# A change to a kernel

A Trainium2 kernel in Tile. Each change is traced through the code before it is run; then its result is given, and at the end why.

## The inputs

From the reference program:

~~~python
D_MODEL = 2048
BATCH = 1
SEQ = 256
DEPTH = 1
D_MIX = D_MODEL
D_RWKV = D_MIX // 2
D_CONV = D_MIX - D_RWKV
HEAD_DIM = 64
N_HEADS = D_RWKV // HEAD_DIM
DECAY_RANK = 64
ICLR_RANK = 64
VMIX_RANK = 32
GATE_RANK = 160
CONV_WIDTH = 31
D_FF = 4 * D_MODEL
D_PLE = 256
RMS_EPS = 1e-6
GN_EPS = 64e-5
LN_EPS = 1e-5
RWKV_COLS = 3 * D_RWKV + DECAY_RANK + ICLR_RANK + GATE_RANK
D_IN = RWKV_COLS + 2 * D_CONV
kernel_name = "hybrid_rwkv7_conformer_conv_block"
_first_inputs = setup_inputs
_narrow_inputs = setup_inputs
~~~

The reference program's inputs, by name, type and shape:

~~~text
x: float32 [1, 256, 2048]
p: float32 [1, 1, 256, 256]
norm_mix_pre: float32 [1, 2048]
norm_mix_post: float32 [1, 2048]
norm_mlp_pre: float32 [1, 2048]
norm_mlp_post: float32 [1, 2048]
w_in: float32 [1, 2048, 5408]
w_in_vmix: float32 [0, 2048, 32]
mu_shift: float32 [1, 3360]
mu_shift_vmix: float32 [0, 32]
w0: float32 [1, 1024]
w_decay_up: float32 [1, 64, 1024]
a0: float32 [1, 1024]
w_iclr_up: float32 [1, 64, 1024]
v0: float32 [0, 1024]
w_vmix_up: float32 [0, 32, 1024]
w_gate_up: float32 [1, 160, 1024]
k_k: float32 [1, 1024]
k_a: float32 [1, 1024]
r_k: float32 [1, 16, 64]
gn_gain: float32 [1, 1024]
gn_bias: float32 [1, 1024]
dw_w: float32 [1, 31, 1024]
dw_b: float32 [1, 1024]
conv_ln_gain: float32 [1, 1024]
conv_ln_bias: float32 [1, 1024]
w_out: float32 [1, 2048, 2048]
w_up: float32 [1, 2048, 8192]
w_down: float32 [1, 8192, 2048]
w_ple: float32 [1, 256, 2048]
norm_ple: float32 [1, 2048]
w_ple_gate: float32 [1, 2048, 2048]
~~~

## The kernel

This version passes the check below. Parts that the changes do not touch are left out, as marked.

~~~python
import math
from contextlib import ExitStack
import numpy as np
import concourse.bass as bass
import concourse.tile as tile
from concourse import mybir
from concourse._compat import with_exitstack
F32 = mybir.dt.float32
F32R = mybir.dt.float32r
I32 = mybir.dt.int32
AF = mybir.ActivationFunctionType
ALU = mybir.AluOpType
P = 128
T = 256
D = 2048
KT = D // P
NP = 8
C = 64
NC = T // C
# ... lines 20 to 26 left out
V8 = ["mu_r", "mu_k", "mu_v", "w0", "a0", "k_k", "k_a", "r_k", "gn_gain", "gn_bias",
# ... lines 28 to 45 left out
NEARLY, NFIRST, LASTD, LASTG = 2, 4, 14, 14
YG = [1, 3]
# ... lines 48 to 51 left out
LAT = {("PE", "ACT"): 230, ("PE", "DVE"): 230, ("ACT", "DVE"): 150, ("ACT", "POOL"): 180,
       ("ACT", "PE"): 420, ("DVE", "PE"): 420, ("POOL", "PE"): 420, ("DVE", "POOL"): 180,
       ("DVE", "ACT"): 150, ("POOL", "DVE"): 100, ("POOL", "ACT"): 100,
       ("DVE", "DVE"): 127, ("ACT", "ACT"): 143, ("POOL", "POOL"): 102}
PS_TAGS = ("acc", "wk", "inv", "seq", "psy", "pb")
# ... lines 57 to 65 left out
class Take:
    def __init__(self, tag, uses=1):
        self.tag, self.uses = tag, uses
class Plan:
    def __init__(self, nc, tc):
        self.nc, self.tc = nc, tc
        self.clock = dict(PE=0.0, DVE=0.0, ACT=0.0, POOL=0.0, SP=0.0)
# ... lines 73 to 82 left out
    def static(self, tag, tiles):
        self.free.setdefault(tag, []).extend((0.0, (lambda t=t: t)) for t in tiles)
    def spawn(self, gen, prio):
        self.n += 1
        task = [prio, self.n, gen, None, True]
        self.tasks.append(task)
# ... lines 89 to 97 left out
    def try_takes(self):
        moved = True
        while moved:
            moved = False
            for task in sorted(self.tasks, key=lambda t: (t[0], t[1])):
                r = task[3]
                if isinstance(r, Wait):
# ... lines 105 to 134 left out
    def run(self, until=None):
        while self.tasks:
# ... lines 137 to 140 left out
            for task in self.tasks:
# ... lines 142 to 149 left out
                cand.append((best[0], task[0], task[1], best, task))
# ... lines 151 to 159 left out
    def issue(self, task, best):
# ... lines 161 to 182 left out
        for b in op.rel:
            b.uses -= 1
            b.end = max(b.end, en)
            if b.uses == 0:
                self.free[b.tag].append((b.end, b.make))
        self.advance(task, None)
    def dma_in(self, dst, src, nbytes, W, rel=(), R=()):
        return Op([("DMA", nbytes / 360.0, lambda: self.nc.sync.dma_start(dst, src), None, 0)], R, W, rel)
# ... lines 191 to 193 left out
    def tt(self, engs, out, a, b, op, n, R, W, rel=()):
        nc = self.nc
        dve = 150 + 1.042 * n + (0 if self.from_psum(R) or n < 128 else PORT)
        alts = []
        for e in engs:
            pen = self.dvepen if e == "DVE" and "POOL" in engs else 0
            if isinstance(e, tuple):
                e, pen = e
            if e == "DVE":
                alts.append((e, dve, lambda: nc.vector.tensor_tensor(out=out, in0=a, in1=b, op=op), None, pen))
            else:
                alts.append((e, 220 + 2.27 * n, lambda: nc.gpsimd.tensor_tensor(out=out, in0=a, in1=b, op=op), None, pen))
        return Op(alts, R, W, rel)
    def stt(self, out, a, s, b, op0, op1, n, R, W, rel=()):
        return Op([("DVE", 210 + 1.042 * n + (0 if self.from_psum(R) or n < 128 else PORT), lambda: self.nc.vector.scalar_tensor_tensor(
            out=out, in0=a, scalar=s, in1=b, op0=op0, op1=op1), None, 0)], R, W, rel)
    def ts(self, engs, out, a, s1, s2, op0, op1, n, R, W, rel=()):
# ... lines 211 to 214 left out
        for e in engs:
            if e == "DVE":
                alts.append((e, 200 + 0.52 * n + (0 if n < 128 else PORT), lambda: self.nc.vector.tensor_scalar(**kw), None,
                             self.dvepen if "POOL" in engs else 0))
            else:
                alts.append((e, 220 + 2.2 * n, lambda: self.nc.gpsimd.tensor_scalar(**kw), None, 0))
        return Op(alts, R, W, rel)
    def act(self, out, a, func, n, R, W, rel=(), bias=None, scale=None, accum=None):
# ... lines 223 to 228 left out
        if func is None:
            return Op([("ACT", c, lambda: self.nc.scalar.copy(out, a), None, 0)], R, W, rel)
        return Op([("ACT", c, lambda: self.nc.scalar.activation(out, a, func, **kw), func, 0)], R, W, rel)
    def copy(self, engs, out, a, n, R, W, rel=()):
        alts = []
        for e in engs:
            if e == "DVE":
                alts.append((e, 155 + 1.042 * n, lambda: self.nc.vector.tensor_copy(out, a), None, 0))
            elif e == "ACT":
                alts.append((e, 150 + 0.835 * n, lambda: self.nc.scalar.copy(out, a), None, 0))
            else:
                alts.append((e, 119 + 3.336 * n, lambda: self.nc.gpsimd.tensor_copy(out, a), None, 0))
        return Op(alts, R, W, rel)
    def memset(self, t, v, W, n=64):
        return Op([("POOL", 36 + 0.9 * n, lambda: self.nc.gpsimd.memset(t, v), None, 0)], (), W)
    def vec(self, c, fn, R, W, rel=()):
        return Op([("DVE", c + 90, fn, None, 0)], R, W, rel)
    def pe(self, c, fn, R, W, rel=()):
        return Op([("PE", c, fn, None, 0)], R, W, rel)
def fp32_mm(m, n):
    return max(2 * m / 1.2 + 4, 4 * (n / 2.4 + 0.5))
class Wait:
    def __init__(self, cond):
        self.cond = cond
# ... lines 253 to 256 left out
class OutTile:
    def __init__(self, where, cols, X, ks, evict, one, tag):
        self.where, self.cols, self.X, self.ks, self.evict, self.one, self.tag = where, cols, X, ks, evict, one, tag
@with_exitstack
def decoder_block(ctx: ExitStack, tc: tile.TileContext, x, p, w_in, w_gd, w_out, w_up, w_down,
                  w_ple, w_gate, w_wa, w_gup, w_cv, vecs, fconst, iconst, out):
    nc = tc.nc
    PSUM = bass.MemoryType.PSUM
    pl = Plan(nc, tc)
    Q = 4
    DP = ("DVE", "POOL")
    PD = ("POOL", "DVE")
# ... lines 269 to 288 left out
    ident = fc[:, 0:P]
    ones = fc[:, P:2 * P]
    bones = fc[:, 2 * P:3 * P]
    mask_ar = fc[:, 3 * P:4 * P]
# ... lines 293 to 296 left out
    def vec(name, j, n=1, rows=P):
        o = VOFF[name] + j
        return vt[:rows, o:o + n]
# ... lines 300 to 304 left out
    H = (slice(0, 64), slice(64, 128))
    def ck(t):
        return t.rearrange("p (c t) -> p c t", c=NC)
    units, tiles = [], []
    wbias = [0.0]
    xch, wch = [0], [0]
    def dma_stream():
        i = 0
        while True:
            yield Wait(lambda: i < len(units))
            u = units[i]
            W = yield Take("W", u.nk // Q)
            st = u.nk // u.chunks
            for c in range(u.chunks):
                if i < Q:
                    yield Wait(lambda: xch[0] >= 2 * i + (c + 1) // 2)
# ... lines 321 to 326 left out
    def split_stream():
        i = 0
        while True:
            yield Wait(lambda: i < len(units) and units[i].W is not None)
            u = units[i]
            for q in range(u.nk // Q):
# ... lines 333 to 337 left out
                yield pl.copy(["ACT", "DVE"] if i < Q else ["ACT"], h, s, n, [(u, q)], [wh])
                yield pl.tt([("DVE", wbias[0] if i >= Q else 0), "POOL"], l, s, h.bitcast(F32), ALU.subtract, n,
# ... lines 340 to 342 left out
    def tile_task(d, acc):
        n, cols = len(d.ks), d.cols
        yield Wait(lambda: d.X() is not None)
        X = d.X()
        for i, k in enumerate(d.ks):
            u, kw = d.where(i)
            q, o = kw // Q, kw % Q
            yield Wait(lambda: q in u.parts)
            wh, wl = u.parts[q]
            h, l = wh.t[:, o, :cols], wl.t[:, o, :cols]
            xk = X.t[:, k, :, :]
# ... lines 354 to 367 left out
            yield pl.pe(358 if d.one else 351, fn, [wh, wl, (X, k)], [acc], rel + ([X] if i == n - 1 else []))
        pl.spawn(d.evict(acc), 1.2)
    def tile_stream():
        i = 0
        while True:
            yield Wait(lambda: i < len(tiles))
# ... lines 374 to 380 left out
    def split_x(src, R, X, k, scale=None, rel=()):
        hi, lo = X.t[:, k, 0, :], X.t[:, k, 1, :]
        if scale is None:
            yield pl.act(hi, src, None, T, R, [(X, k, 0)])
            yield pl.tt(DP, lo, src, hi.bitcast(F32), ALU.subtract, T, R + [(X, k, 0)], [(X, k)], rel)
        else:
            yield pl.act(hi, src, AF.Identity, T, R, [(X, k, 0)], scale=scale)
            yield pl.stt(lo, src, scale, hi.bitcast(F32), ALU.mult, ALU.subtract, T,
                         R + [(X, k, 0)], [(X, k)], rel)
    def rstd_bcast(tok_ap, R, eps, tag, res, scale, rel=(), early=None):
        st = yield Take("st")
        yield pl.act(st.t, tok_ap, AF.Sqrt, 2, R, [st], rel, bias=bias_cache[eps], scale=scale)
        yield pl.vec(80, lambda: nc.vector.reciprocal(st.t, st.t), [st], [st])
        ps = yield Take(tag, 1 + (early is not None) * NEARLY)
        yield pl.pe(220, lambda: [nc.tensor.transpose(ps.t[:, h * P:(h + 1) * P], st.t[:, h:h + 1].to_broadcast([P, P]), ident)
                                  for h in range(2)],
                    [st, "fc"], [ps], [st])
        seen = []
        if early is not None:
            early(ps, seen)
            yield Wait(lambda: len(seen) == NEARLY)
        yield pl.act(res.t, ps.t[:, :T], None, T, [ps] + seen, [res], [ps])
    def rms_rstd(ss, R, eps, tag, res, early=None):
        ps = yield Take(tag)
        yield pl.pe(440, lambda: [nc.tensor.matmul(ps.t[:, h:h + 1], ss.t[:, h * P:(h + 1) * P], ones[:, 0:1],
                                                   start=True, stop=True) for h in range(2)],
                    R + ["fc"], [ps], [ss])
        yield from rstd_bcast(ps.t[:, 0:2], [ps], eps, tag, res, 1.0 / D, [ps], early)
    def sumsq(items, ss, W, engs=PD):
        for n, (src, R) in enumerate(items):
            last = n == len(items) - 1
            if n == 0:
                yield pl.act(ss.t, src, AF.Square, T, R, [ss])
            else:
                sq = yield Take("sqt")
                yield pl.act(sq.t, src, AF.Square, T, R, [sq])
                yield pl.tt(engs, ss.t, ss.t, sq.t, ALU.add, T, [ss, sq], [ss] + ([W] if last else []), [sq])
    S = {}
    pa = ExitStack()
    ca = pa.enter_context(tc.tile_pool(name="ca", bufs=1))
    tp = pa.enter_context(tc.tile_pool(name="tp", bufs=1))
    ps_wk = pa.enter_context(tc.tile_pool(name="ps_wk", bufs=2, space=PSUM))
    ps_inv = pa.enter_context(tc.tile_pool(name="ps_inv", bufs=2, space=PSUM))
    ps_seq = pa.enter_context(tc.tile_pool(name="ps_seq", bufs=1, space=PSUM))
    ps_y = pa.enter_context(tc.tile_pool(name="ps_y", bufs=1, space=PSUM))
    reg(ps_wk, "wk", 2, [P, 2 * T])
    reg(ps_inv, "inv", 2, [P, 2 * T])
    reg(ps_seq, "seq", 1, [P, 2 * T])
    reg(ps_y, "psy", 1, [P, 2 * T])
    for tag, cnt, shape in (
# ... lines 431 to 438 stand in the diff
            ("gup", 1, [P, 2, P]), ("gt", 1, [P, T]), ("u", 2, [P, 3 + T]), ("cw", 1, [P, 4, 8, 32])):
        reg(tp, tag, cnt, shape)
    for tag, cnt, shape in (("udh", 1, [P, NC, 8]), ("udl", 1, [P, NC, 8]), ("E", 2, [P, NC, 8, 8]), ("gh", 1, [P, 2, P]), ("gl", 1, [P, P])):
        reg(tp, tag, cnt, shape, F32R)
    ic = ca.tile([P, 2, C], I32, name="ic")
    b8r = ca.tile([P, P], F32R, name="b8r")
    omu = ca.tile([P, 27], F32, name="omu")
    warm = ca.tile([P, 1], F32, name="warm")
    omka = ca.tile([P, NP], F32, name="omka")
    ones1k = ca.tile([P, P], F32, name="ones1k")
    wa = ca.tile([P, T], F32, name="wa")
    gd = ca.tile([P, 2, T], F32, name="gd")
    gdh = ca.tile([P, 2, T], F32R, name="gdh")
    gdl = ca.tile([P, T], F32R, name="gdl")
    csum = ca.tile([P, T], F32, name="csum")
# ... lines 454 to 459 stand in the diff
        return t.rearrange("p (c t) -> p c t", c=NC)
    def setup():
        yield pl.dma_in(vt, vecs, P * NV * 4, ["vt"])
        pl.spawn(dma_stream(), 0.5)
        xr = yield Take("mac", 2 * KT)
        xhl = yield Take("hl", 43)
        S["xr"], S["xhl"] = xr, xhl
        for g in range(8):
            yield Wait(lambda: wch[0] >= 4 * (g // 2) + 1 + 2 * (g % 2))
            yield pl.dma_in(xr.t[:, 2 * g:2 * g + 2, :], x[:, 2 * g:2 * g + 2, :], P * 2 * T * 4,
                            [(xr, 2 * g), (xr, 2 * g + 1)])
# ... lines 471 to 482 stand in the diff
        ps = yield Take("wk")
        z = rbst[0].rearrange("p c h t -> p (c h t)")
        for n in range(WARM):
            yield pl.pe(860, lambda: nc.tensor.matmul(ps.t[:, :T], z[:, :P], z[:, T:], start=True, stop=True),
                        [rbst[0].name], [ps], [ps] if n == WARM - 1 else [])
        yield pl.ts(["DVE"], omu[:, 0:24], vec("mu_r", 0, 24), -1.0, 1.0, ALU.mult, ALU.add, 24, ["vt"], [("omu", 0)])
        yield pl.ts(["DVE"], omu[:, 24:27], vec("mu_wa", 0, 3), -1.0, 1.0, ALU.mult, ALU.add, 3, ["vt"], ["omu"])
        yield pl.copy(["DVE"], b8r, bones8, P, ["fc"], ["b8r"])
        yield pl.ts(["DVE"], omka, vec("k_a", 0, 8), -1.0, 1.0, ALU.mult, ALU.add, 8, ["vt"], ["omka"])
        yield pl.ts(["DVE"], ones1k, ones, 1.0 / 1024, None, ALU.mult, None, P, ["fc"], ["ones1k"])
    def x_split():
        yield Wait(lambda: "xhl" in S)
        xr, xhl = S["xr"], S["xhl"]
        for k in range(KT):
            yield from split_x(xr.t[:, k, :], [(xr, k), "vt"], xhl, k, vec("g_pre", k), [xr])
    def x_norm():
        yield Wait(lambda: "xhl" in S)
        xr = S["xr"]
        ss = yield Take("ssq")
# ... lines 502 to 512 left out
        yield from rms_rstd(ss, ["ssx"], RMS_EPS, "wk", r)
        S["rstd"] = r
        yield pl.act(warm, bias_cache[1e-6], AF.Sigmoid, 1, (), ["warm"])
    def scaled(acc, o, W, cols=P):
        yield Wait(lambda: "rstd" in S)
        r = S["rstd"]
        yield pl.tt(["DVE"], o, acc.t[:cols, :T], r.t[:cols], ALU.mult, T, [acc, r], [W], [acc])
    def zshift(acc, o, W, mu, j=0, cols=P):
        zp = yield Take("zp", 1)
        yield pl.memset(zp.t[:, 0:1], 0.0, [(zp, 0)], 1)
        yield from scaled(acc, zp.t[:cols, 1:], zp, cols)
        mu, om = vec(mu, j, rows=cols), omu[:cols, VOFF[mu] + j if VOFF[mu] < 24 else 24 + VOFF[mu] - VOFF["mu_wa"] + j:][:, 0:1]
        d = yield Take("zt", 1)
        yield pl.act(d.t[:cols], zp.t[:cols, 1:], AF.Identity, T, [zp, "omu"], [d], scale=om)
        a, b = zp.t[:cols, 0:T], d.t[:cols]
        if len(o.shape) == 3:
            a, b = ck(a), ck(b)
        yield pl.stt(o, a, mu, b, ALU.mult, ALU.add, T, [d, zp, (zp, 0), "vt"], [W], [d, zp])
    def ev_wa(acc):
        yield from zshift(acc, wa, "wa", "mu_wa")
# ... lines 533 to 545 stand in the diff
    def ev_gd(part, cols):
        def f(acc):
            yield from zshift(acc, gd[:cols, part, :], ("gd", part), "mu_gd", part, cols)
            yield pl.act(gd[:cols, part, :], gd[:cols, part, :], AF.Sigmoid, T, [("gd", part)], [("gd", part)])
            yield pl.copy(["ACT"], gdh[:cols, part, :], gd[:cols, part, :], T, [("gd", part)], [("gdh", part)])
            r = slice(64, 96) if part else slice(0, P)
            o = gdh[r, 1, :] if part else gdl
            yield pl.tt(PD, o, gd[r, part, :], gdh[r, part, :].bitcast(F32), ALU.subtract, T,
                        [("gd", part), ("gdh", part)], [("gdl", part)])
        return f
    prs = [dict() for _ in range(NP)]
    done = [0]
    def ev_z(j, kind):
        def f(acc):
            pr = prs[j]
            if kind == "v":
                b = yield Take("vd", 2)
                yield from zshift(acc, b.t[:, :, 0, :], b, "mu_v", j)
                yield pl.act(b.t[:, :, 1, :], b.t[:, :, 0, :], None, T, [b], [(b, 1)])
# ... lines 565 to 567 left out
            pr["z" + kind] = b
        return f
    def decay(j):
        pr = prs[j]
        yield Wait(lambda: "sg" in S)
# ... lines 573 to 577 left out
        Ep = yield Take("Ep", 5)
        yield pl.memset(Ep.t[:, :, 0:1], 1.0, [(Ep, 0)], 4)
        yield pl.act(Ep.t[:, :, 1:], ck(L.t), AF.Exp, T, [L], [Ep], [L], scale=-CDEC)
        Em = yield Take("Em", 3)
        yield pl.act(Em.t, ck(L.t), AF.Exp, T, [L], [Em], [L], scale=CDEC)
        pr["Ep"], pr["Em"] = Ep, Em
    def keys(j):
        pr = prs[j]
        yield Wait(lambda: "zk" in pr and "sg" in S)
        zk, sg = pr["zk"], S["sg"]
        icl = sg.t[:, NP + j, :]
        kkr = yield Take("kkr", 3)
        yield pl.act(kkr.t, zk.t, AF.Identity, T, [zk], [kkr], [zk], scale=vec("k_k", j))
        sq = yield Take("sq")
        yield pl.act(sq.t, kkr.t, AF.Square, T, [kkr], [sq])
        psn = yield Take("wk")
        yield pl.pe(560, lambda: [nc.tensor.matmul(psn.t[:, 2 * h:2 * h + 2], sq.t[:, h * P:(h + 1) * P], bones[:, 0:P:C],
# ... lines 595 to 599 left out
        yield pl.ts(PD, kp.t, icl, vec("k_a", j), omka[:, j:j + 1], ALU.mult, ALU.add, T,
                    [(sg, 1, j), "omka"], [kp])
        yield pl.act(n4.t, n4.t, AF.Sqrt, 4, [n4], [n4])
        yield pl.tt(PD, kp.t, kp.t, zk.t, ALU.mult, T, [kp, zk], [kp], [zk])
        rn = yield Take("rn")
        yield pl.vec(80, lambda: nc.vector.reciprocal(n4.t, n4.t), [n4], [n4])
        yield pl.vec(202, lambda: nc.vector.tensor_copy(rn.t, n4.t[:, :, None].to_broadcast([P, 4, C])),
                     [n4], [rn], [n4])
        prn = yield Take("wk")
        yield pl.pe(340, lambda: [nc.tensor.transpose(prn.t[:, h * P:(h + 1) * P],
                                                      rn.t[:, 2 * h:2 * h + 2, :].rearrange("p a t -> p (a t)"), ident)
                                  for h in range(2)],
                    [rn, "fc"], [prn], [rn])
        yield pl.tt(["DVE"], kkr.t, kkr.t, prn.t[:, :T], ALU.mult, T, [kkr, prn], [kkr], [prn])
        bk = yield Take("bk")
        yield pl.tt(PD, bk.t, kkr.t, icl, ALU.mult, T, [kkr, (sg, 1, j)], [bk], [sg, kkr])
        pr["kkr"], pr["kp"], pr["bk"] = kkr, kp, bk
    def chunk_mats(j):
        pr = prs[j]
        yield Wait(lambda: all(n in pr for n in ("kkr", "kp", "bk", "Ep", "Em", "zr")))
        kkr, kp, bk, Ep, Em, zr = (pr[n] for n in ("kkr", "kp", "bk", "Ep", "Em", "zr"))
        arK = yield Take("arK")
        BK = yield Take("BK", 4)
# ... lines 623 to 631 stand in the diff
        SL = (slice(1, 3), slice(0, 2))
        U = yield Take("U")
        rb = yield Take("rb")
        pams = []
        for h in range(2):
            pam = yield Take("wk", 3)
            pams.append(pam)
# ... lines 639 to 665 stand in the diff
        yield Wait(lambda: "zv" in pr)
        vd = pr["zv"]
        pvt = yield Take("wk", 2)
        yield pl.pe(620, lambda: [
            nc.tensor.transpose(pvt.t[:, c * P:(c + 1) * P], vd.t[:, c].rearrange("p a t -> p (a t)"), ident)
            for c in range(NC)], [vd, (vd, 1)], [pvt], [vd])
        pv = pvt.t.rearrange("p (c h t) -> p c h t", c=NC, h=2)
        SV = yield Take("SV")
        SAV = yield Take("SAV")
        for h in range(2):
            o = H[1 - h]
            yield pl.copy(["ACT"], SV.t[o, :, h, :], pv[o, :, h, :], T, [pvt], [(SV, h)], [pvt])
            yield pl.memset(SV.t[H[h], 0, h, :], 0.0, [(SV, 0, h)], 64)
            yield pl.copy(["POOL", "ACT"], SAV.t[o, :, h, :], SV.t[o, :, h, :], T, [(SV, h)], [(SAV, h)])
        pr["SV"], pr["SAV"] = SV, SAV
    def bonus(j):
        pr = prs[j]
        yield Wait(lambda: all(n in pr for n in ("zr", "kp", "zv")))
        zr, kp, vd = pr["zr"], pr["kp"], pr["zv"]
        rk = yield Take("rk")
        yield pl.stt(rk.t, zr.t, vec("r_k", j), kp.t, ALU.mult, ALU.mult, T, [zr, kp], [rk], [zr, kp])
        pb = yield Take("wk")
        yield pl.pe(430, lambda: nc.tensor.matmul(pb.t[:, :T], bones, rk.t, start=True, stop=True),
                    [rk], [pb], [rk])
        bv = yield Take("bv")
        yield pl.tt(["DVE"], ck(bv.t), vd.t[:, :, 0, :], ck(pb.t[:, :T]), ALU.mult, T, [pb, vd], [bv], [pb, vd])
# ... lines 692 to 695 left out
        yield pl.copy(["ACT"], gh.t, gup.t, 2 * P, [gup], [gh])
        yield pl.tt(PD, gl.t, gup.t[:, 0, :], gh.t[:, 0, :].bitcast(F32), ALU.subtract, P, [gup, gh], [gl])
        s32 = slice(32, 64)
        yield pl.tt(PD, gh.t[s32, 1, :], gup.t[s32, 1, :], gh.t[s32, 1, :].bitcast(F32), ALU.subtract, P, [gup, gh],
                    [(gh, 1)], [gup])
        pg = yield Take("wk")
# ... lines 702 to 707 left out
        gs = yield Take("gs")
        yield pl.copy(["ACT"], gs.t, pg.t[:, :T], T, [pg], [gs], [pg])
        pr["bv"], pr["gs"] = bv, gs
    def inverse(j):
        pr = prs[j]
        Y = yield Take("Y")
        yield pl.copy(["POOL"], Y.t, d8[:, None, :].to_broadcast([P, NC, 8]), 32, ["fc"], [Y])
        yield Wait(lambda: "U" in pr)
        U = pr["U"]
        Uk = [(U, 0), (U, 1)]
        sh = [P, NC, 8, 8]
        um = yield Take("um")
        yield pl.tt(["DVE"], um.t, U.t.rearrange("p c (q j) -> p c q j", q=8),
                    m8[:, None, :, None].to_broadcast(sh), ALU.mult, T, Uk + ["fc"], [um])
        ud = yield Take("ud")
        yield pl.vec(335, lambda: nc.vector.tensor_reduce(out=ud.t, in_=um.t.rearrange("p c q j -> p c j q"),
                                                          axis=mybir.AxisListType.X, op=ALU.add), [um], [ud], [um])
        udh = yield Take("udh")
        udl = yield Take("udl")
        yield pl.copy(["DVE"], udh.t, ud.t, 32, [ud], [udh])
        yield pl.tt(["DVE"], udl.t, ud.t, udh.t.bitcast(F32), ALU.subtract, 32, [ud, udh], [udl], [ud])
        es = []
        for b in (udh, udl):
            e = yield Take("E")
            yield pl.tt(PD, e.t, b.t[:, :, None, :].bitcast(F32).to_broadcast(sh),
                        d8[:, None, :, None].to_broadcast(sh), ALU.mult, T, [b], [e], [b])
            es.append(e)
        pe = yield Take("inv")
        yield pl.pe(214, lambda: [nc.tensor.matmul(pe.t[:, :T], b8r, e.t.rearrange("p c a b -> p (c a b)"),
                                                   start=(n == 0), stop=(n == 1)) for n, e in enumerate(es)],
                    es + ["b8r"], [pe], es)
        Ab = pe.t[:, :T].rearrange("p (c a b) -> p c a b", c=NC, a=8)
        tmp = pe.t[:, T:T + 32].rearrange("p (c j) -> p c j", c=NC)
        for u in range(7):
            n = 7 - u
            yield pl.tt(["DVE"], tmp[:, :, 0:n], Y.t[:, :, u:u + 1].to_broadcast([P, NC, n]),
# ... lines 744 to 746 left out
        XT = yield Take("XT")
        yield pl.tt(["DVE"], XT.t.rearrange("p c (q t) -> p c q t", q=8), Y.t[:, :, None, :].to_broadcast(sh),
                    m8[:, None, :, None].to_broadcast(sh), ALU.mult, T, [Y, "fc"], [XT], [Y])
        X = yield Take("X")
        yield pl.vec(335, lambda: nc.vector.transpose(X.t, XT.t), [XT], [X])
# ... lines 752 to 756 left out
        sh3 = [P, NC, 2, 32]
        for lv in range(2):
            pT = yield Take("inv")
            yield pl.pe(580, lambda: [nc.tensor.matmul(c32(pT.t[g], c), U.t[g, c, b], X.t[g, c, b], start=True, stop=True)
                                      for c in range(NC) for g, b in zip(G, B)], Uk + [X], [pT])
            yield pl.copy(["ACT"], Tc.t, v4(pT.t[:, :P]), P, [pT], [Tc], [pT])
            pX = yield Take("inv")
            yield pl.pe(580, lambda: [nc.tensor.matmul(c32(pX.t[g], c), Tc.t[g, c, :], XT.t[g, c, b], start=True, stop=True)
                                      for c in range(NC) for g, b in zip(G, B)], [Tc, XT], [pX])
            yield pl.vec(335, lambda: nc.vector.copy_predicated(
                XT.t.rearrange("p c (b t) -> p c b t", b=2),
                ic[:, lv].rearrange("p (b t) -> p b t", b=2)[:, None].to_broadcast(sh3),
                v4(pX.t[:, :P])[:, :, None, :].to_broadcast(sh3)), [pX, XT, "ic"], [XT], [pX])
            if lv == 0:
                yield pl.vec(335, lambda: nc.vector.transpose(X.t, XT.t), [XT], [X])
        yield pl.vec(202, lambda: nc.vector.transpose(X.t[:, :, 0:32], XT.t[:, :, 0:32]), [XT], [X])
        pT2 = yield Take("inv", 2)
        yield pl.pe(570, lambda: [nc.tensor.matmul(c32(pT2.t[G[2 * h + 1]], c), U.t[G[2 * h], c, 32:64],
                                                   X.t[G[2 * h], c, 0:32], start=True, stop=True)
                                  for c in range(NC) for h in range(2)], Uk + [X], [pT2], [U, X])
        for h, e in ((0, "ACT"), (1, "DVE")):
            g = G[2 * h + 1]
            yield pl.copy([e], Tc.t[g], v4(pT2.t[g, :P]), P, [pT2], [(Tc, h)], [pT2])
        pX2 = yield Take("inv", 2)
        yield pl.pe(570, lambda: [nc.tensor.matmul(c32(pX2.t[G[2 * h]], c), Tc.t[G[2 * h + 1], c, :],
                                                   XT.t[G[2 * h + 1], c, 32:64], start=True, stop=True)
                                  for c in range(NC) for h in range(2)], [(Tc, 0), (Tc, 1), XT], [pX2], [Tc])
# ... lines 784 to 820 stand in the diff
                    sd = yield Take("sd", 2)
# ... lines 822 to 833 stand in the diff
                        yield pl.stt(o, i0, dc, sd.t[H[h]], ALU.mult, ALU.add, C, [ps, (sd, h)],
                                     [(SV, c + 1, h)], [ps, sd])
            if c in YG:
                cs = range(YG[YG.index(c) - 1] + 1 if YG.index(c) else 0, c + 1)
                yield pl.pe(200 + 480 * len(cs), lambda: yfn(cs), [k for q in cs for k in savk(q)]
                            + [(SV, q, h) for q in cs for h in range(2)] + [(rb, 0), (rb, 1), (arK, 0, 1), (arK, 1, 1)],
                            [(psy, lastc)], [arK, rb, SV, SAV, BKT, Ep] if lastc else [])
        seqlock[0] += 1
        ysb = yield Take("ysb")
        yield pl.copy(["ACT"], ysb.t.rearrange("p a t -> p (a t)"), psy.t[:, :T], T, [(psy, False), (psy, True)], [ysb], [psy])
        pl.spawn(group_norm(j, ysb), 1.1)
    def group_norm(j, ysb):
        pr = prs[j]
        X3 = mybir.AxisListType.X
        s4 = yield Take("s4")
        yield pl.vec(335, lambda: nc.vector.tensor_reduce(out=s4.t, in_=ysb.t, axis=X3, op=ALU.add), [ysb], [s4])
        yield pl.ts(["DVE"], s4.t, s4.t, 1.0 / 64, None, ALU.mult, None, 4, [s4], [s4])
        cen = yield Take("cen")
        yield pl.tt(["DVE"], cen.t, ysb.t, s4.t[:, :, None].to_broadcast([P, 4, C]), ALU.subtract, T,
# ... lines 853 to 857 left out
        yield pl.act(v4s.t, v4s.t, AF.Sqrt, 4, [v4s], [v4s], bias=bias_cache[GN_EPS], scale=1.0 / 64)
        yield pl.vec(90, lambda: nc.vector.reciprocal(v4s.t, v4s.t), [v4s], [v4s])
        yield pl.tt(DP, cen.t, cen.t, v4s.t[:, :, None].to_broadcast([P, 4, C]), ALU.mult, T,
                    [cen, v4s], [cen], [v4s])
        pgn = yield Take("psy")
        yield pl.pe(340, lambda: [nc.tensor.transpose(pgn.t[:, q * P:(q + 1) * P],
                                                      cen.t[:, 2 * q:2 * q + 2, :].rearrange("p a t -> p (a t)"),
                                                      ident) for q in range(2)], [cen], [pgn], [cen])
        bv, gs = pr["bv"], pr["gs"]
        yield pl.stt(bv.t, pgn.t[:, :T], vec("gn_gain", j), bv.t, ALU.mult, ALU.add, T, [pgn, bv], [bv], [pgn])
        y = S["y"]
        yield pl.stt(y.t[:, j, :], bv.t, vec("gn_bias", j), gs.t, ALU.add, ALU.mult, T, [bv, gs], [(y, j)], [bv, gs])
        done[0] += 1
    def start_pair(j):
        for g, pr in ((decay, 2.0), (keys, 2.0), (chunk_mats, 1.9), (values, 2.1), (bonus, 2.2),
                      (inverse, 1.5), (recur, 1.0)):
            pl.spawn(g(j), pr + 0.01 * j)
    cvs = [dict() for _ in range(NP)]
# ... lines 876 to 884 left out
    def ev_gate(j):
        def f(acc):
# ... lines 887 to 889 left out
            yield Wait(lambda: "u" in cvs[j])
            u = cvs[j]["u"]
            lin = u.t[:, 3:]
            yield pl.tt(PD, lin, lin, gt.t, ALU.mult, T, [gt, u], [u], [gt])
# ... lines 894 to 896 left out
    def taps(j):
        u = cvs[j]["u"]
        cv = yield Take("cv")
        for b in range(2):
            pr = yield Take("wk")
            for g in (2 * b, 2 * b + 1):
                o = (g % 2) * T
                yield pl.pe(600, lambda: [
                    nc.tensor.matmul(pr.t[32 * i:32 * i + 32, o:o + T], ident[:, 32 * g:32 * g + 32],
                                     u.t[:, i:i + T], start=True, stop=True) for i in range(4)],
                            [u, (u, 0), "fc"], [pr], [u] if g == 3 else [])
            yield pl.copy(["ACT"], cv.t[:, 2 * b:2 * b + 2, 28:], pr.t.rearrange("p (g t) -> p g t", g=2), 2 * T,
                          [pr], [(cv, b)], [pr])
        cw = cvs[j]["cw"]
        y = S["y"]
        a = y.t[:, NP + j, :]
        ka = (y, NP + j, "c")
        ps = yield Take("inv")
        for m in range(8):
            yield pl.pe(500, lambda: [
                nc.tensor.matmul(ps.t[32 * g:32 * g + 32, :T], cw.t[:, g, m, :], cv.t[:, g, 4 * m:4 * m + T],
                                 start=(m == 0), stop=(m == 7)) for g in range(4)],
                        [cw, (cv, 0), (cv, 1)], [ps], [cw, cv] if m == 7 else [])
        yield pl.act(a, ps.t[:, :T], AF.Identity, T, [ps], [ka], [ps], bias=vec("dw_b", j))
        if cdone[0] == 0:
            yield pl.copy(["POOL"], csum, a, T, [ka], ["csum"])
        else:
            yield pl.tt(PD, csum, csum, a, ALU.add, T, [ka, "csum"], ["csum"])
        cdone[0] += 1
    def layer_norm():
        yield Wait(lambda: cdone[0] == NP)
        y = S["y"]
        pm = yield Take("wk", NP)
        yield pl.pe(430, lambda: nc.tensor.matmul(pm.t[:, :T], ones1k, csum, start=True, stop=True),
                    ["csum", "ones1k"], [pm])
        for j in range(NP):
            a = y.t[:, NP + j, :]
            yield pl.tt(["DVE"], a, a, pm.t[:, :T], ALU.subtract, T, [pm, (y, NP + j, "c")], [(y, NP + j, "m")], [pm])
            if j == 0:
                yield pl.act(csq, a, AF.Square, T, [(y, NP + j, "m")], ["csq"])
            else:
                sq = yield Take("sqt")
                yield pl.act(sq.t, a, AF.Square, T, [(y, NP + j, "m")], [sq])
                yield pl.tt(PD, csq, csq, sq.t, ALU.add, T, ["csq", sq], ["csq"] + (["csqf"] if j == NP - 1 else []), [sq])
        pv = yield Take("wk")
# ... lines 942 to 945 left out
        for j in range(NP):
            def fin(j=j):
                a = y.t[:, NP + j, :]
                k = (y, NP + j, "n")
                yield pl.tt(DP, a, a, csq, ALU.mult, T, ["crs", (y, NP + j, "m")], [k])
# ... lines 951 to 953 left out
                yield pl.tt(PD, a, a, g.t, ALU.mult, T, [k, g], [(y, NP + j)], [g])
                done[0] += 1
            pl.spawn(fin(), LNP + 0.01 * j)
    def y_split():
        yield Wait(lambda: "yhl" in S)
# ... lines 959 to 961 left out
    def y_take():
        y = yield Take("y", KT)
        S["y"] = y
        yield Wait(lambda: "sg" in S)
        S["yhl"] = yield Take("hl", 2 * KT)
    def mac_take():
        yield Wait(lambda: "sg" in S)
        S["mac"] = yield Take("mac", KT)
    def ev_out(half, i):
        def f(acc):
            yield Wait(lambda: "mac" in S)
            m = S["mac"]
            if half == 0:
                yield pl.copy(["ACT"], m.t[:, i, :], acc.t[:, :T], T, [acc], [(m, i, 0)], [acc])
# ... lines 976 to 982 left out
    def add_tile(unit, X, ks, evict, k0=0, new=True, one=False):
        if new:
            units.append(unit)
        tiles.append(OutTile(lambda i: (unit, k0 + i), unit.cols, X, ks, evict, one, "acc"))
    def add_group(src, X, evicts, one=False, tags=("acc",) * Q, chunks=1):
        us = [Unit(src[q], KT, P, chunks=chunks) for q in range(Q)]
        units.extend(us)
        for n, (ev_, tag) in enumerate(zip(evicts, tags)):
            tiles.append(OutTile(lambda i, n=n: (us[i // Q], n * Q + i % Q), P, X, range(KT), ev_, one, tag))
# ... lines 992 to 1015 left out
    for n, (kind, j) in enumerate(ORDER):
# ... lines 1017 to 1044 left out
    def ev_e(i):
        def f(acc):
            yield Wait(lambda: "eT" in S)
# ... lines 1048 to 1057 left out
    def e_take():
# ... lines 1059 to 1064 left out
        for i in range(KT):
            yield pl.stt(e.t[:, i, :], e.t[:, i, :], vec("g_ple", i), r.t, ALU.mult, ALU.mult, T,
# ... lines 1067 to 1073 left out
    def residual(mname, ssname, gname, xin, xout, hlname, hl_uses, scale, after):
        yield Wait(lambda: mname in S and ssname in S)
        m, ss = S[mname], S[ssname]
        r = yield Take("rstd", KT - NEARLY)
        yield Wait(lambda: "xT" in S)
        xT = S["xT"]
        def one(k, X, rs, engs, seen):
            t = yield Take("rt")
            yield pl.tt(engs, t.t, m.t[:, k, :], rs.t[:, :T], ALU.mult, T, [(m, k), rs], [t], [m, rs])
            seen.append(t)
            yield pl.stt(xT.t[:, k, :], t.t, vec(gname, k), xT.t[:, k, :], ALU.mult, ALU.add, T,
                         [t, (xT, k) if xin == 0 else (xT, k, xin)], [(xT, k, xout)], [t])
            yield from split_x(xT.t[:, k, :], [(xT, k, xout)], X, k,
                               None if scale is None else vec(scale, k))
        def first(ps, seen):
            for k in range(NEARLY):
                pl.spawn(one(k, X, ps, ["DVE"], seen), 1.05 + 0.001 * k)
        X = yield Take("hl", hl_uses)
        S[hlname] = X
        yield from rms_rstd(ss, [ssname], RMS_EPS, "pb", r, first)
        for k in range(NEARLY, KT):
            pl.spawn(one(k, X, r, PD, []), (1.05 if k < NFIRST else 1.3) + 0.001 * k)
# ... lines 1096 to 1103 left out
    def f_take(q):
        yield Wait(lambda: q == 0 or f"fhl{q - 1}" in S)
        S[f"fhl{q}"] = yield Take("fhl", KT)
    def mac2_take():
        yield Wait(lambda: "x1hl" in S)
        S["mac2"] = yield Take("mac", KT)
    def ev_up(q, i):
        def f(acc):
            t = yield Take("gt2")
            yield from gather(acc, t.t, t)
            yield Wait(lambda: "r2" in S)
            r = S["r2"]
            fb = yield Take("f")
            yield pl.stt(fb.t, t.t, 0.0, r.t, ALU.max, ALU.mult, T, [t, r], [fb], [t, r])
            yield pl.tt(PD, fb.t, fb.t, fb.t, ALU.mult, T, [fb], [fb])
            yield Wait(lambda: f"fhl{q}" in S)
            yield from split_x(fb.t, [fb], S[f"fhl{q}"], i, None, [fb])
        return f
    def ev_down(q, i):
        def f(acc):
            yield Wait(lambda: "mac2" in S)
# ... lines 1125 to 1131 left out
            else:
                t = yield Take("gt2")
                yield from gather(acc, t.t, t)
                yield pl.tt(DP if last else PD, m.t[:, i, :], m.t[:, i, :], t.t, ALU.add, T, [t, (m, i, 0)],
# ... lines 1136 to 1171 left out
    pl.run(lambda: done[0] == 2 * NP)
# ... lines 1173 to 1188 left out
        pl.slots(tag, 1, lambda tag=tag: sm.tile([P, Q, P], F32R, tag=tag + "b", name=tag + "b", bufs=1), t0)
# ... lines 1190 to 1204 left out
def _consts():
# ... lines 1206 to 1214 left out
    f[:, 4 * P:4 * P + T] = (np.arange(T) % C) != 0
# ... lines 1216 to 1221 left out
def _layout(a):
# ... lines 1223 to 1228 left out
    for j in range(NP):
        for o in (k0, r0, v0):
            blocks.append(w[:, o + j * P:o + (j + 1) * P])
    blocks.append(w[:, g0:g0 + P])
    for j in range(NP):
        blocks.append(w[:, c0 + j * P:c0 + (j + 1) * P])
        blocks.append(w[:, c0 + 1024 + j * P:c0 + 1024 + (j + 1) * P])
# ... lines 1236 to 1247 left out
    g["w_wa"] = np.ascontiguousarray(
        np.concatenate([a["w_decay_up"][0], a["w_iclr_up"][0]], 0).reshape(P, NP, P))
    gu = a["w_gate_up"][0].reshape(160, NP, P)
# ... lines 1251 to 1253 left out
    src = {"mu_r": mu[0:1024], "mu_k": mu[1024:2048], "mu_v": mu[2048:3072],
           "w0": a["w0"][0], "a0": a["a0"][0], "k_k": a["k_k"][0], "k_a": a["k_a"][0],
# ... lines 1256 to 1268 left out
    dw = dw.reshape(8, 4, NP, 4, 32).transpose(1, 4, 2, 3, 0)
    wc = np.zeros((4, 32, NP, 4, 8, 32), np.float32)
    for c in range(32):
        wc[:, c, :, :, :, c] = dw[:, c]
    g["w_cv"] = np.ascontiguousarray(wc.reshape(P, NP, 4, 8, 32).transpose(1, 0, 2, 3, 4))
    g["fconst"], g["iconst"] = _consts()
    return g
_ARGS = ["x", "p", "w_in", "w_gd", "w_out", "w_up", "w_down", "w_ple", "w_gate", "w_wa", "w_gup",
         "w_cv", "vecs", "fconst", "iconst"]
def kernel(**inputs):
# ... lines 1279 to 1283 left out
    for name in _ARGS:
        arr = np.ascontiguousarray(g[name])
        arrays[f"in_{name}_dram"] = arr
        args.append(nc.dram_tensor(f"in_{name}_dram", arr.shape, mybir.dt.from_np(arr.dtype),
# ... lines 1288 to 1294 left out
~~~

## The check

Each version is built for the chip and then run in the instruction-level simulator with its race detector on. The run must end, and the outputs must be finite and agree with the reference within bounds. A version can fail by a data race, a semaphore race, a deadlock, NaN or inf, wrong values, a read of memory that it has not written, or a refusal by the build. The simulator fills memory that was never written with NaN and refuses most reads of bytes that still belong to an earlier tile. Tile gives a tile its slot at its first write; tiles of one tag take their slots in the order in which the code first writes them, while other ready work may be reordered; a deadlock over slots is found when the kernel is built.

## Change 1, to the kernel above

~~~diff
--- before.py
+++ after.py
@@ -431,8 +431,8 @@
             ("zt", 2, [P, T]), ("zp", 2, [P, T + 1]), ("zk", 1, [P, T]), ("zr", 2, [P, T]),
             ("vd", 2, [P, NC, 2, C]), ("L", 1, [P, T]), ("Ep", 2, [P, NC, C + 1]), ("Em", 1, [P, NC, C]),
             ("kkr", 1, [P, T]), ("sq", 1, [P, T]), ("rn", 1, [P, 4, C]), ("n4", 1, [P, 4]), ("bk", 1, [P, T]), ("kp", 1, [P, T]),
-            ("arK", 2, [P, NC, 2, P]), ("BK", 1, [P, NC, 3, C]), ("SV", 2, [P, NC, 2, C]),
-            ("SAV", 2, [P, NC, 2, C]), ("BKT", 2, [P, NC, 2, C]), ("XT", 2, [P, NC, C]), ("X", 1, [P, NC, C]),
+            ("arK", 2, [P, NC, 2, 2, C]), ("BK", 1, [P, NC, 3, C]), ("SV", 2, [P, NC, 2, C]),
+            ("SAV", 2, [P, NC, 2, C]), ("BKT", 2, [P, NC, 2, C]), ("XT", 1, [P, NC, C]), ("X", 1, [P, NC, C]),
             ("Tc", 1, [P, NC, 32]), ("U", 2, [P, NC, C]), ("ud", 1, [P, NC, 8]), ("Y", 1, [P, NC, 8]),
             ("um", 1, [P, NC, 8, 8]), ("rh", 2, [P, C]), ("sd", 2, [P, C]), ("ysb", 1, [P, 4, C]),
             ("cen", 1, [P, 4, C]), ("s4", 3, [P, 4]), ("rk", 1, [P, T]), ("bv", 2, [P, T]), ("gs", 2, [P, T]),
@@ -454,6 +454,8 @@
     csq = ca.tile([P, T], F32, name="csq")
     rbst = [ca.tile([P, NC, 2, C], F32, name=f"rbst{i}") for i in range(2)]
     pl.static("rb", rbst)
+    xbst = [ca.tile([P, NC, 2, C], F32, name=f"xbst{i}") for i in range(1)]
+    pl.static("XB", xbst)
     cvst = [ca.tile([P, 4, VW], F32, name=f"cvst{i}") for i in range(1)]
     pl.static("cv", cvst)
     def v4(t):
@@ -471,12 +473,14 @@
             xch[0] += 1
         yield pl.dma_in(fc, fconst, P * NFC * 4, ["fc"])
         wu = yield Take("arK", NP)
-        yield pl.dma_in(wu.t.rearrange("p a b t -> p (a b) t"), w_wa, P * NP * P * 4, [wu])
+        yield pl.dma_in(wu.t.rearrange("p a b h t -> p (a b) (h t)"), w_wa, P * NP * P * 4, [wu])
         S["wu"] = wu
         yield pl.dma_in(ic, iconst, P * 2 * C * 4, ["ic"])
     def setup2():
         yield pl.act(warm, bias_cache[1e-6], AF.Sqrt, 1, (), ["warm"])
         for t in rbst:
+            yield pl.memset(t, 0.0, [t.name], 512)
+        for t in xbst:
             yield pl.memset(t, 0.0, [t.name], 512)
         for t in cvst:
             yield pl.memset(t, 0.0, [t.name], 4 * VW)
@@ -533,13 +537,16 @@
         yield pl.act(wa[0:64], wa[0:64], AF.Tanh, T, ["wa"], ["wa"])
         sg = yield Take("mac", NP)
         wu = S["wu"]
-        wut = wu.t.rearrange("p a b t -> p (a b) t")
+        wut = wu.t.rearrange("p a b h t -> p (a b) (h t)")
         for j in range(NP):
-            for i, (rows, bn) in enumerate(((H[0], "w0"), (H[1], "a0"))):
+            pws = []
+            for i in range(2):
                 pw = yield Take("wk")
-                yield pl.pe(fp32_mm(P, T), lambda: nc.tensor.matmul(pw.t[:, :T], wut[rows, j, :], wa[rows],
-                                                                     start=True, stop=True),
-                            ["wa", wu], [pw], [wu] if i else [])
+                pws.append(pw)
+            yield pl.pe(720, lambda: [nc.tensor.matmul(pws[i].t[:, :T], wut[H[i], j, :], wa[H[i]], start=True, stop=True)
+                                      for i in range(2)], ["wa", wu], pws, [wu])
+            for i, bn in enumerate(("w0", "a0")):
+                pw = pws[i]
                 yield pl.act(sg.t[:, i * NP + j, :], pw.t[:, :T], AF.Sigmoid, T, [pw], [(sg, i, j)], [pw],
                              bias=vec(bn, j))
         S["sg"] = sg
@@ -623,9 +630,9 @@
         pr["arK"], pr["BK"] = arK, BK
         yield pl.tt(DP, BK.t[:, :, 1, :], ck(bk.t), Em.t, ALU.mult, T, [bk, Em], [(BK, 1)], [bk, Em])
         for h in range(2):
-            yield pl.stt(arK.t[H[h], :, h, 0:C], ck(kkr.t)[H[h]], -1.0, Ep.t[H[h], :, 0:C], ALU.mult, ALU.mult,
+            yield pl.stt(arK.t[H[h], :, 0, h, :], ck(kkr.t)[H[h]], -1.0, Ep.t[H[h], :, 0:C], ALU.mult, ALU.mult,
                          T, [kkr, Ep, (Ep, 0)], [(arK, h, 0)], [kkr, Ep])
-            yield pl.tt(PD, arK.t[H[h], :, h, C:2 * C], ck(zr.t)[H[h]], Ep.t[H[h], :, 1:], ALU.mult, T,
+            yield pl.tt(PD, arK.t[H[h], :, 1, h, :], ck(zr.t)[H[h]], Ep.t[H[h], :, 1:], ALU.mult, T,
                         [zr, Ep], [(arK, h, 1)], [zr, Ep])
             yield pl.tt(DP, BK.t[H[h], :, 2 - 2 * h, :], ck(kp.t)[H[h]], Em.t[H[h]], ALU.mult, T,
                         [kp, Em], [(BK, 2 + h)], [kp, Em])
@@ -639,27 +646,27 @@
         yield pl.pe(1350, lambda: [
             nc.tensor.matmul(pams[h].t[:, c * P:(c + 1) * P],
                              BK.t[H[h], c, SL[h], :].rearrange("p a t -> p (a t)"),
-                             arK.t[H[h], c, h, :], start=True, stop=True) for c in range(NC) for h in range(2)],
+                             arK.t[H[h], c, :, h, :], start=True, stop=True) for c in range(NC) for h in range(2)],
             [(BK, i) for i in (1, 2, 3)] + [(arK, h, i) for h in range(2) for i in range(2)], pams, [BK] * 2)
         for h, pam in enumerate(pams):
             pm = v4(pam.t)
             o, m = H[1 - h], H[h]
             yield pl.tt(["DVE"], U.t[m], pm[m, :, 0:C],
                         mask_ar[m, None, 0:C].to_broadcast([64, NC, C]), ALU.mult, T, [pam], [(U, h)], [pam])
-            yield pl.tt(["DVE"], arK.t[o, :, h, :], pm[o],
-                        mask_ar[o, None, :].to_broadcast([64, NC, P]), ALU.mult, 512, [pam], [(arK, h, 2)], [pam])
+            yield pl.tt(["DVE"], arK.t[o, :, :, h, :], pm[o].rearrange("p c (a t) -> p c a t", a=2),
+                        mask_ar[o, None, :].rearrange("p n (a t) -> p n a t", a=2).to_broadcast([64, NC, 2, C]), ALU.mult, 512, [pam], [(arK, h, 2)], [pam])
             yield pl.tt(["DVE"], rb.t[m, :, h, :], pm[m, :, C:2 * C],
                         mask_ar[m, None, C:2 * C].to_broadcast([64, NC, C]), ALU.mult, T, [pam], [(rb, h)], [pam])
         pr["U"], pr["rb"] = U, rb
         BKT = yield Take("BKT")
-        for h in range(2):
-            pbt = yield Take("wk")
-            yield pl.pe(590, lambda: [
-                nc.tensor.transpose(pbt.t[:, c * C:(c + 1) * C],
-                                    BK.t[H[h], c, SL[h], :].rearrange("p a t -> p (a t)"),
-                                    ident[H[h], H[h]]) for c in range(NC)],
-                [(BK, 1), (BK, 2 + h)], [pbt], [BK])
-            yield pl.copy(["ACT"], BKT.t[:, :, h, :], ck(pbt.t[:, :T]), T, [pbt], [(BKT, h)], [pbt])
+        pbt = yield Take("wk")
+        yield pl.pe(930, lambda: [
+            nc.tensor.transpose(pbt.t[:, h * T + c * C:h * T + (c + 1) * C],
+                                BK.t[H[h], c, SL[h], :].rearrange("p a t -> p (a t)"),
+                                ident[H[h], H[h]]) for h in range(2) for c in range(NC)],
+            [(BK, i) for i in (1, 2, 3)], [pbt], [BK] * 2)
+        yield pl.copy(["ACT"], BKT.t.rearrange("p c h t -> p h c t"), pbt.t.rearrange("p (h c t) -> p h c t", h=2, c=NC),
+                      2 * T, [pbt], [BKT], [pbt])
         pr["BKT"] = BKT
     def values(j):
         pr = prs[j]
@@ -784,37 +791,43 @@
         for h, e in ((0, "ACT"), (1, "DVE")):
             g = G[2 * h]
             yield pl.copy([e], XT.t[g, :, 32:64], v4(pX2.t[g, :P]), P, [pX2], [(XT, h)], [pX2])
-        pr["XT"] = XT
+        XB = yield Take("XB")
+        for h in range(2):
+            yield pl.copy(["ACT", "POOL"], XB.t[H[h], :, h, :], XT.t[H[h]], T, [XT, (XT, 0), (XT, 1)], [(XB, h)],
+                          [XT] if h else [])
+        pr["XB"] = XB
     seqlock = [0]
     def recur(j):
         pr = prs[j]
-        yield Wait(lambda: seqlock[0] == j and all(n in pr for n in ("XT", "SV", "SAV", "BKT", "bv", "gs")))
-        XT, SV, SAV, BKT, arK, rb, Ep = (pr[n] for n in ("XT", "SV", "SAV", "BKT", "arK", "rb", "Ep"))
+        yield Wait(lambda: seqlock[0] == j and all(n in pr for n in ("XB", "SV", "SAV", "BKT", "bv", "gs")))
+        XB, SV, SAV, BKT, arK, rb, Ep = (pr[n] for n in ("XB", "SV", "SAV", "BKT", "arK", "rb", "Ep"))
         psy = yield Take("psy")
         def savk(c):
             return [(SAV, 0), (SAV, 1), (SAV, c, 0), (SAV, c, 1)]
         def yfn(cs):
             r = []
-            for c in cs:
-                for h in range(2):
-                    o = (c // 2) * P + h * C
-                    yo = psy.t[H[c % 2], o:o + C]
-                    r.append(nc.tensor.matmul(yo, arK.t[:, c, h, C:2 * C], SV.t[:, c, h, :], start=True, stop=False))
-                    r.append(nc.tensor.matmul(yo, rb.t[:, c, h, :], SAV.t[:, c, h, :], start=False, stop=True))
+            for h in range(2):
+                for n in range(2):
+                    for c in cs:
+                        o = (c // 2) * P + h * C
+                        yo = psy.t[H[c % 2], o:o + C]
+                        a, b = (arK.t[:, c, 1, h, :], SV) if n == 0 else (rb.t[:, c, h, :], SAV)
+                        r.append(nc.tensor.matmul(yo, a, b.t[:, c, h, :], start=(n == 0), stop=(n == 1)))
             return r
         for c in range(NC):
             lastc = c == NC - 1
-            ps = yield Take("seq", 2 if lastc else 3 if c == 0 else 3)
-            yield pl.pe(440, lambda: [nc.tensor.matmul(ps.t[H[h], 0:C], arK.t[:, c, h, 0:C], SV.t[:, c, h, :],
-                                                       start=True, stop=True) for h in range(2)],
+            ps = yield Take("seq", 2 if lastc else 4)
+            yield pl.pe(215, lambda: nc.tensor.matmul(ps.t[:, 0:P], arK.t[:, c, 0].rearrange("p h t -> p (h t)"), SV.t[:, c, :, :],
+                                                      start=True, stop=True),
                         [(arK, h, q) for h in range(2) for q in (0, 2)] + [(SV, 0), (SV, 1), (SV, c, 0), (SV, c, 1)], [ps])
             rh = yield Take("rh")
-            yield pl.copy(["DVE"], rh.t, ps.t[:, 0:C], C, [ps], [rh])
-            yield pl.pe(440, lambda: [nc.tensor.matmul(ps.t[H[h], C:2 * C], XT.t[H[h], c, :], rh.t[H[h]],
-                                                       start=True, stop=True) for h in range(2)],
-                        [XT, (XT, 0), (XT, 1), rh], [ps], [rh] + ([XT] if lastc else []))
-            yield pl.copy(["DVE"], SAV.t[H[0], c, 0, :], ps.t[H[0], C:2 * C], C, [ps], [(SAV, c, 0)], [ps] if lastc else [])
-            yield pl.copy(["ACT"], SAV.t[H[1], c, 1, :], ps.t[H[1], C:2 * C], C, [ps], [(SAV, c, 1)], [ps])
+            for h, e in ((0, "DVE"), (1, "ACT")):
+                yield pl.copy([e], rh.t[H[h]], ps.t[H[h], h * C:(h + 1) * C], C, [ps], [(rh, h)])
+            yield pl.pe(130, lambda: nc.tensor.matmul(ps.t[:, P:P + C], XB.t[:, c].rearrange("p a t -> p (a t)"), rh.t,
+                                                      start=True, stop=True),
+                        [(XB, 0), (XB, 1), (rh, 0), (rh, 1)], [ps], [rh] + ([XB] if lastc else []))
+            for h, e in ((0, "DVE"), (1, "ACT")):
+                yield pl.copy([e], SAV.t[H[h], c, h, :], ps.t[H[h], P:P + C], C, [ps], [(SAV, c, h)], [ps])
             if not lastc:
                 sds = []
                 if c:
@@ -822,12 +835,11 @@
                     for h in range(2):
                         yield pl.act(sd.t[H[h]], SV.t[H[h], c, h, :], AF.Identity, C, [(SV, c, h)], [(sd, h)],
                                      scale=Ep.t[H[h], c, C:C + 1])
-                yield pl.pe(440, lambda: [nc.tensor.matmul(ps.t[H[h], 2 * C:3 * C], BKT.t[:, c, h, :],
-                                                           SAV.t[:, c, h, :], start=True, stop=True)
-                                          for h in range(2)], savk(c) + [(BKT, 0), (BKT, 1)], [ps])
+                yield pl.pe(215, lambda: nc.tensor.matmul(ps.t[:, 2 * P:3 * P], BKT.t[:, c].rearrange("p h t -> p (h t)"), SAV.t[:, c, :, :],
+                                                          start=True, stop=True), savk(c) + [BKT], [ps])
                 for h in range(2):
                     dc = Ep.t[H[h], c, C:C + 1]
-                    o, i0 = SV.t[H[h], c + 1, h, :], ps.t[H[h], 2 * C:3 * C]
+                    o, i0 = SV.t[H[h], c + 1, h, :], ps.t[H[h], 2 * P + h * C:2 * P + (h + 1) * C]
                     if c == 0:
                         yield pl.ts(["DVE"], o, i0, dc, None, ALU.mult, None, C, [ps], [(SV, c + 1, h)], [ps])
                     else:
~~~

### Trace

1. The hunks, in order.
- Pool table: `arK` becomes [P,NC,2,2,C], the same 4 KiB per partition; `XT` drops from 2 slots to 1.
- New static `xbst`, tag "XB", [P,NC,2,C] fp32, 2 KiB per partition.
- `setup`: the rearrange of `wu` follows the new shape; `setup2` zeroes `xbst`.
- `ev_wa`: two "wk" tiles are taken, and both row-half matmuls go into one op.
- `chunk_mats`: `arK` is indexed [c, kind, h]; the eight BK transposes write one tile `pbt`; one ScalarE copy fills `BKT`.
- `inverse`: XT is copied into the diagonal blocks of XB.
- `yfn`: loop order becomes h, n, c.
- `recur`: three merged matmuls into the "seq" tile at columns 0:128, 128:192, 256:384; `rh` is copied by two engines; the use count of `ps` changes.

2. Space. XT frees 1 KiB per partition and XB adds 2 KiB, a net 1 KiB. The total cannot be formed, because other pools are left out. PSUM tags are unchanged.

3. `wu` view. `(a b) (h t)` gives [P, 8, 128], the shape of `w_wa` (`reshape(P, NP, P)`). The flat layout is the same as before, so the load is intact.

4. `ev_wa`. The matmuls read `wa[H[0]]` and `wa[H[1]]`, two different row tiles. They write `pws[0]` and `pws[1]`, two live tiles of [P,512] fp32, one 2 KiB bank each, so they share no bank. `wu` has NP uses and is released once per j, 8 in all. Holding both "wk" slots at once can stall if another task holds one while it needs the second; the `pams` loop takes two the same way. The rest of `try_takes` is left out.

5. `arK` relayout. Writes go to `arK.t[H[h], :, 0, h, :]`, `[H[h], :, 1, h, :]` and `[o, :, :, h, :]`. Together they cover all 128 partitions for both kinds and both heads. The moving operand `arK.t[H[h], c, :, h, :]` is 2 runs of 64 with step 128, in order a then r, as `0:C`, `C:2*C` were. The masked write has four dims [64,NC,2,C] with one PSUM input, and `um` already takes a four-dim output. Every later reader finds its bytes written.

6. The merged transposes. The line is `nc.tensor.transpose(pbt.t[:, h * T + c * C:h * T + (c + 1) * C], BK.t[H[h], c, SL[h], :]..., ident[H[h], H[h]]) for h in range(2) for c in range(NC)`.
- h=0, c=0: input partitions 0:64, output columns 0:64, all 128 partitions.
- h=0, c=3: input partitions 0:64, columns 192:256, bytes 768:1024.
- h=1, c=0: input partitions 64:128, columns 256:320, bytes 1024:1280.
- h=1, c=3: input partitions 64:128, columns 448:512.
`pbt` is [P, 2*T] fp32, 2048 bytes, one bank. The Trainium skill, "TensorE: Matmul & The Clock Gate", states that the row of the tile position follows the start partition of the operands, and that matmuls on different row groups run concurrently. So h=0 uses the row tile at 0 and h=1 the row tile at 64.

7. Does anything keep the h=1 writes off the bank while the h=0 writes are in flight? The fifth transpose follows the fourth directly on TensorE, inside one `pl.pe`. The columns are disjoint, so the two writes share no bytes. Matmuls start and end in program order, but that does not stop them overlapping. The Trainium skill, "PSUM — Partial Sum Buffer", states that different row tiles cannot access one bank at the same time, that software must synchronize them, and that two such writes into one bank and quadrant raise the collision. Both write all four quadrants. Tile gives two TensorE instructions queue order only, which is not enough across row tiles. The removed block took one `pbt` per h, so each row tile had its own tile, and that separation went with it. This is a PSUM bank conflict, present from pair j=0.

8. `BKT` copy. The source is read as `p h c t` and the destination view is `p h c t`, so head h, chunk c lands at `BKT[:, c, h, :]`. `BK` has 4 uses, released 2 by `pams` and 2 here.

9. XB. The memset zeroes all of it, and the copies write only `XB.t[H[h], :, h, :]`, so the off-diagonal blocks stay 0. As stationary operand [128, (a t)], column (a,t) contracts only partitions H[a], which gives `XT[H[a]].T @ rh[H[a]]` on output partitions H[a]. XT is released at h=1, so one slot is enough. XB is released at the last chunk, and the next `Take("XB")` follows that release.

10. The merged state matmuls. `arK.t[:, c, 0]` is 128 contiguous columns and `SV.t[:, c, :, :]` is [128,128]. The output block (h, h') sits at partitions H[h], columns h'*64. The copies read `ps.t[H[h], h * C:(h + 1) * C]`, the diagonal. All SV bytes read are written: `SV.t[o, :, h, :]` by `values`, `SV.t[H[h], c, h, :]` by the memset or the previous chunk. The third matmul is read at `2 * P + h * C`, again the diagonal. All three contract over 128 partitions, a single row tile. The DVE and ACT copies read different quadrants of the bank, partitions 0:64 and 64:128.

11. Uses of `ps`. For c=0, two SAV copies and two `ts` release it: 4. For c=1 and c=2, two copies and two `stt`: 4. For c=3, two copies: 2. This matches `2 if lastc else 4`.

12. `yfn` with `YG = [1, 3]`. For cs = 0,1 and h=0: start on c=0 at partitions 0:64, columns 0:64; start on c=1 at partitions 64:128; then both accumulate. Does the second start clear the bits of the first group? The Trainium skill, "PSUM — Partial Sum Buffer", limits the clearing to the quadrants written: quadrants 0-1 for c=0 and 2-3 for c=1. For h=1 the starts come after the h=0 groups have closed, and only bits are cleared. For cs = 2,3 the columns are 128:256 with the same split. The sums come out right.

13. Weighing. The arithmetic, the use counts and the first writes hold on the printed lines. The 1 KiB of growth is an open but small risk of refusal at build. The one fault found is in steps 6 and 7: transposes from row tiles 0 and 64 write one PSUM bank back to back with no semaphore between them, on every pair and every schedule. The forecast is that the run stops on this bank conflict in `chunk_mats(0)`, reported as a data race.

Verdict before the run: it fails with a data race (chance of passing: 14 in 100).

### Result

The version failed with a data race.

~~~text
PsumBankConflict: PSUM bank conflict (core 0): PE WRITE(wk_1119) and the earlier PE WRITE(wk_1119) both use PSUM bank 3, partitions 0-31, and nothing orders them: the earlier instruction is PE instruction #522 and engine PE is only synchronized with PE instructions through #490. PSUM collision: two Tensor Engine matmuls from different row tiles (stationary operands at SBUF partitions 0 and 64, tiling mode 64x128) write the same PSUM bank quadrant (partitions 0-127 and 0-127) without ordering. The PE array runs different row tiles of one tiling mode concurrently; on trn2 this is NRT error 1004 (PSUM_COLLISION) at 4 or more fp32 columns per matmul and silently wrong sums at 1-2 columns.
Prior Instruction I-1133 :  PE Matmult out=[dt.float32@wk_1119_set+192:[[512, 128], [1, 64]]] in=[dt.float32@fc_71_set:[[912, 64], [1, 64]], dt.float32@BK_983_set+640:[[768, 64], [1, 128]]] start_tensor_calc=True stop_tensor_calc=True is_transpose=True tile_size=(64, 128) tile_position=(0, 0) 
Current Instruction I-1134 :  PE Matmult out=[dt.float32@wk_1119_set+256:[[512, 128], [1, 64]]] in=[dt.float32@fc_71_set+58432:[[912, 64], [1, 64]], dt.float32@BK_983_set+49152:[[768, 64], [1, 128]]] start_tensor_calc=True stop_tensor_calc=True is_transpose=True tile_size=(64, 128) tile_position=(64, 0) 
~~~

## Trying a fix

Steps 6 and 7 found this fault. I-1133 writes `wk_1119` from column 192 at tile position (0, 0), the h=0, c=3 transpose; I-1134 writes from column 256 at (64, 0), the h=1, c=0 one. Both use bank 3. Each row half needs its own PSUM tile.

~~~diff
--- before.py
+++ after.py
@@ -660,12 +660,15 @@
         pr["U"], pr["rb"] = U, rb
         BKT = yield Take("BKT")
-        pbt = yield Take("wk")
+        pbts = []
+        for h in range(2):
+            pbt = yield Take("wk")
+            pbts.append(pbt)
         yield pl.pe(930, lambda: [
-            nc.tensor.transpose(pbt.t[:, h * T + c * C:h * T + (c + 1) * C],
+            nc.tensor.transpose(pbts[h].t[:, c * C:(c + 1) * C],
                                 BK.t[H[h], c, SL[h], :].rearrange("p a t -> p (a t)"),
                                 ident[H[h], H[h]]) for h in range(2) for c in range(NC)],
-            [(BK, i) for i in (1, 2, 3)], [pbt], [BK] * 2)
-        yield pl.copy(["ACT"], BKT.t.rearrange("p c h t -> p h c t"), pbt.t.rearrange("p (h c t) -> p h c t", h=2, c=NC),
-                      2 * T, [pbt], [BKT], [pbt])
+            [(BK, i) for i in (1, 2, 3)], pbts, [BK] * 2)
+        for h in range(2):
+            yield pl.copy(["ACT"], BKT.t[:, :, h, :], ck(pbts[h].t[:, :T]), T, [pbts[h]], [(BKT, h)], [pbts[h]])
         pr["BKT"] = BKT
     def values(j):
@@ -837,5 +840,5 @@
                                      scale=Ep.t[H[h], c, C:C + 1])
                 yield pl.pe(215, lambda: nc.tensor.matmul(ps.t[:, 2 * P:3 * P], BKT.t[:, c].rearrange("p h t -> p (h t)"), SAV.t[:, c, :, :],
-                                                          start=True, stop=True), savk(c) + [BKT], [ps])
+                                                          start=True, stop=True), savk(c) + [(BKT, 0), (BKT, 1)], [ps])
                 for h in range(2):
                     dc = Ep.t[H[h], c, C:C + 1]
~~~

The two live "wk" tiles lie in different banks, so transposes at rows 0 and 64 no longer share one. Each tile is released once by its copy, and `BK` still counts 4. Holding both slots could stall the plan, but `BK` has one slot, so a later `chunk_mats` cannot take `pams` meanwhile, and `ev_wa` is finished. The merged products in `recur` contract over all 128 rows. A fault in lines not yet reached remains possible, though a pass is clearly likelier. Chance of passing: 88 in 100.

The patched version passed the check.

The run confirms that with one "wk" tile per row half the conflict is gone and no second fault shows; the patched version was not run on a chip. The patch cures the fault. It gives up the single `pbt` and the single 512-column copy into `BKT`, but keeps the eight transposes in one `pl.pe`. That the plan does not stall while both slots are held is shown for this schedule, as parts of `Plan` are left out.

## Why change 1 failed

The rule that decides the case is in the message and in the Trainium skill, "PSUM — Partial Sum Buffer": different row tiles may not write one bank quadrant at once, and software must order them. Before the change, each h took its own `pbt`: the two halves lay in different banks, or in one bank only after the copy had read the first half.

A chip would likely be harmed too (not run): message and page both give error 1004 from 4 fp32 columns per matmul, and these write 64.

The trace in hindsight. Steps 6 and 7 decided it, and they hold.

The doubt of step 2 about the extra 1 KiB is settled, since the version was built and ran. The patched version keeps `ev_wa`, XB, `yfn` and the merged state matmuls, so the simulator accepts what steps 4, 5 and 9 to 12 describe. Step 4 rested on the left-out part of `try_takes` and step 2 on left-out pools. The message does not name the pair j; j=0 is likely.

To carry over. When matmuls or transposes are merged into one PSUM tile, compare the start partitions of their operands. If they lie in different row tiles of one tiling mode and write the same quadrants of one bank, disjoint columns do not help: each row tile needs its own bank, or a wait or an explicit drain between them.
